# A change to a kernel

A Trainium2 kernel in raw Bass. Each change is traced through the code before it is run; then its result is given, and at the end why.

## The inputs

From the reference program:

~~~python
D_MODEL = 1024
BATCH = 1
SEQ = 256
DEPTH = 1
CHUNK = 128
N_SGU_GROUPS = 8
SGU_WIDTH = D_MODEL
SGU_GROUP_DIM = SGU_WIDTH // N_SGU_GROUPS
N_HEADS = 8
HEAD_DIM = 128
ATTN_WIDTH = N_HEADS * HEAD_DIM
Q_BLOCK = 128
D_FF = -(-8 * D_MODEL // (3 * 256)) * 256
EPS = 1e-6
_IN_SIZES = (SGU_WIDTH, SGU_WIDTH, ATTN_WIDTH, ATTN_WIDTH, ATTN_WIDTH, D_MODEL, D_MODEL, N_HEADS)
IN_WIDTH = sum(_IN_SIZES)
IN_SPLITS = tuple(int(s) for s in np.cumsum(_IN_SIZES)[:-1])
GRID_W = 64
N_MEM = 256
HEAD_DIM_2 = 64
MIX_WIDTH = D_MODEL
POOL_WIDTH = MIX_WIDTH // 4
POOL_WINDOWS = (2, 4, 8, 16)
POOL_GROUP = POOL_WIDTH // len(POOL_WINDOWS)
MLSTM_WIDTH = MIX_WIDTH // 4
MLSTM_HEADS = MLSTM_WIDTH // HEAD_DIM_2
MLSTM_CHUNK = 128
MLSTM_CONV = 5
ATTN_Q_WIDTH = MIX_WIDTH // 2
ATTN_Q_HEADS = ATTN_Q_WIDTH // HEAD_DIM_2
ATTN_KV_HEADS = ATTN_Q_HEADS // 4
ATTN_KV_WIDTH = ATTN_KV_HEADS * HEAD_DIM_2
ROPE_THETA = 10000.0
IN_COLS = sum(IN_SPLITS_2)
CA_HEADS = 4
N_EXPERTS = 16
def setup_inputs(seed=0):
    out = dict(first_inputs(seed))
    for name, value in second_inputs(seed + 1).items():
        if name != "x":
            out[name + "_2"] = value
    return out
def setup_inputs(seed=0):
    import zlib
    import numpy as np
    out = dict(_drawn_inputs(seed))
    spreads = {}
    factors = {'norm_mix_g_2': 2.904,
     'pool_scale_2': 4.181,
     'mlstm_norm_g_2': 6.765,
     'q_norm_g_2': 8.0,
     'k_norm_g_2': 8.0,
     'norm_mem_g_2': 8.0,
     'norm_ffn_g_2': 3.372}
    for name, (base, spread) in spreads.items():
        noise = np.random.default_rng([zlib.crc32(name.encode()), seed]).standard_normal(out[name].shape)
        drawn = base * np.exp(spread * noise) if base else spread * noise
        out[name] = jnp.asarray(drawn.astype(out[name].dtype))
    for name, factor in factors.items():
        out[name] = (out[name] * factor).astype(out[name].dtype)
    return out
~~~

## The kernel

This version passes the check below. Parts that the changes do not touch are left out, as marked.

~~~python
from contextlib import ExitStack
import numpy as np
import concourse.bass as bass
from concourse import mybir
F32 = mybir.dt.float32
F32R = mybir.dt.float32r
ALU = mybir.AluOpType
ACT = mybir.ActivationFunctionType
AX = mybir.AxisListType
P = 128
TOK, D = 256, 1024
TT = TOK // P
KT = D // P
NC = 512
# ... lines 15 to 33 left out
DN_SLOTS = EFF // NC
# ... lines 35 to 92 left out
def build(nc, A, out):
    ctx = ExitStack()
    with ctx:
# ... lines 96 to 98 left out
        def sig(name):
            if name not in sems:
                sems[name] = ctx.enter_context(nc.semaphore(name))
            return sems[name]
# ... lines 103 to 115 left out
        junkA = sb("junkA", NC)
# ... lines 117 to 185 left out
        RQ = xn_b[:, 0:1280].rearrange("p (t i n) -> p t i n", t=TT, n=P)
# ... lines 187 to 193 left out
        SQ4 = [sb_b[:, 0:D], junkA[:, :], vs_b[:, 0:NC]]
        P3 = vs_b[:, :].rearrange("p (h t k) -> p h t k", h=4, t=TT)
        PT3 = xn_b[:, 0:2048].rearrange("p (h k q) -> p h k q", h=4, k=2)
        QT = big[:, 0:2048].rearrange("p (h n) -> p h n", h=H1)
        KTt = big[:, 2048:4096].rearrange("p (h n) -> p h n", h=H1)
# ... lines 199 to 246 left out
        psA = ctx.enter_context(nc.psum_tensor("psA", [P, 4, NC], F32))
        psB = ctx.enter_context(nc.psum_tensor("psB", [P, 4, NC], F32))
# ... lines 249 to 258 left out
        def add(name, parts, halves=None):
# ... lines 260 to 273 left out
        def add_cols(name, w, c0, n=NC, halves=None):
            src = k_major(w)
            h = KT // 2
            add(name, [(lambda s, a=a: s[:, 0:KT * n].rearrange("p (k n) -> p k n", k=KT)[:, a:a + h, :],
                        src[:, a:a + h, c0:c0 + n]) for a in (0, h)], halves)
        def add_rows(name, w, k0, nk, halves=None):
            src = k_major(w)
            h = nk // 2
            add(name, [(lambda s, a=a: s.rearrange("p (k n) -> p k n", k=4)[:, a:a + h, :],
                        src[:, k0 + a:k0 + a + h, :]) for a in (0, h)], halves)
        w_in, w_in2 = A["w_in"][0], A["w_in_2"][0]
        for name in ("vs", "u", "ga", "q", "k", "va", "gb"):
            for c in range(2):
                add_cols(f"{name}{c}", w_in, W1[name] + c * NC, halves="cols" if name in ("q", "k") else NC)
        for c in range(2):
            add_cols(f"wout{c}", A["w_out"][0], c * NC, halves=NC)
        add_cols("wkv0", A["ca_wkv_2"][0], 0)
        for c in range(N_GU):
            add(f"gu{c}", [(lambda s, o=o: s.rearrange("p (k n) -> p k n", k=KT)[:, :, o:o + GU],
# ... lines 293 to 296 left out
        add_cols("wkv1", A["ca_wkv_2"][0], NC)
        add_cols("mqk", w_in2, W2["mq"], halves="cols")
        add_cols("mvo", w_in2, W2["mv"], halves=NC)
        add_cols("aq", w_in2, W2["aq"], halves=NC)
        add("akvup", [(lambda s, o=o: s.rearrange("p (k n) -> p k n", k=KT)[:, :, o:o + 256],
                       k_major(w_in2)[:, :, c0:c0 + 256]) for o, c0 in ((0, W2["ak"]), (256, W2["up"]))], halves=NC)
        for c in range(2):
            w = A["w_out_2"][0][:, c * NC:(c + 1) * NC]
            add(f"wout2{c}", [(lambda s: s.rearrange("p (k n) -> p k n", k=KT)[:, 0:4, :], k_major(w)[:, 0:4, :])] +
# ... lines 306 to 331 left out
        def after_slot(eng, name):
            if name in pieces:
                eng.wait_ge(sig("piece_used"), pieces[name][-1][0] + 1)
            else:
                eng.wait_ge(sig("slot_used"), X_SLOTS + plain_no[name] + 1)
# ... lines 337 to 340 left out
        ROOTS = dict(n1=(R1, VV[:, 0:2], power[:, 0:2]), ln=MEAN, post1=MEAN, n2=MEAN, post2=MEAN, n3=MEAN,
# ... lines 342 to 367 left out
        def _(sp):
# ... lines 369 to 374 left out
            def load(i):
                if i >= SLOTS:
# ... lines 377 to 379 left out
                    else:
                        after_slot(sp, last)
                for b, (dst, src) in enumerate(plan[i]):
                    sp.dma_start(dst, src).then_inc(sig("first_half_loaded") if i + b == 0 else loaded_sem(i), 16)
# ... lines 384 to 415 left out
            after_slot(sp, "wout21")
            expert_load(4)
            after_slot(sp, "wq")
# ... lines 419 to 424 left out
            after_slot(sp, "wo")
# ... lines 426 to 437 left out
            for t in range(TT):
                for c in range(2):
                    sl = slice(c * NC, (c + 1) * NC)
# ... lines 441 to 444 left out
        def _(pe):
# ... lines 446 to 488 left out
            def feat_major_split(pair, name, tag=None, rows=(0, 1), feats=(0, 1)):
                for b in rows:
                    for f in feats:
                        for j, x, w, wait_x in passes(name, b, HTS, tag if f == 0 else None, count=(f == 0)):
                            for k in range(KT):
                                wait_x(k)
                                ins = pe.matmul(psA[:, 2 * pair + b, f * TOK:(f + 1) * TOK], w[:, k, f * P:(f + 1) * P], x[:, k, :],
                                                start=(j == 0 and k == 0), stop=(j == 2 and k == KT - 1))
                        if f == 1:
                            ins.then_inc(sig("piece_used"), 1)
            def feat_major_wide(ps, name, tag=None):
                for b in range(2):
                    n, view = pieces[name][b]
                    if b == 0:
                        assert where[name] == used[0], name
                        used[0] += 1
                    elif name == "gu0":
                        pe.wait_ge(sig("mk_ready"), 2)
                    hi, lo = (part[n % 2].rearrange("p (k n) -> p k n", k=KT) for part in (W_HI, W_LO))
                    for f in range(2):
                        dst = ps[:, 2 * b + f, :]
                        fs = slice(f * P, (f + 1) * P)
                        if f == 0:
                            pe.wait_ge(sig("hi_ready"), n + 1)
                        if tag and b == 0 and f == 0:
                            for i, x_ready in enumerate(("xh_ready", "xl_ready")):
                                for k in range(KT):
                                    pe.wait_ge(sig(x_ready), SPLIT_TURNS.index(tag) * 4 + k // 2 + 1)
                                    pe.matmul(dst[:, i * TOK:(i + 1) * TOK], hi[:, k, fs], HTS[i][:, k, :],
                                              start=(i == 0 and k == 0), stop=False, skip_group_check=True)
                        else:
                            for k in range(KT):
                                pe.matmul(dst, hi[:, k, fs], HTW[:, k, :], start=(k == 0), stop=False, skip_group_check=True)
                        if f == 0:
                            pe.wait_ge(*lo_signal(n))
                        for k in range(KT):
                            ins = pe.matmul(dst[:, 0:TOK], lo[:, k, fs], HTS[0][:, k, :], start=False, stop=(k == KT - 1),
                                            skip_group_check=True)
                    ins.then_inc(sig("piece_used"), 1)
# ... lines 528 to 547 left out
                        ins = pe.transpose(psB[:, k // 2, (k % 2) * TOK + t * P:(k % 2) * TOK + (t + 1) * P],
                                           src[:, t, k * P:(k + 1) * P], ident)
                        if t == TT - 1 and k % 2 == 1:
                            ins.then_inc(sig("turned"), 1)
            def turn_tile(tag, ps, t, x_ready):
                for k in range(KT):
                    pe.wait_ge(sig(x_ready), 2 * t + k // (KT // 2) + 1)
                    ins = pe.transpose(ps[:, k // 2, (k % 2) * TOK + t * P:(k % 2) * TOK + (t + 1) * P],
                                       X[:, t, k * P:(k + 1) * P], ident)
                    if k % 2 == 1 and t == 1:
                        ins.then_inc(sig("turned"), 1)
            pe.wait_ge(sig("ident_vecs_loaded"), 16 * 2)
            pe.transpose(psA[:, 0, 0:NROW], VROWS, C("ident", NROW, NROW)).then_inc(sig("cols_tr"), 1)
            keep_warm(psA[:, 1, 0:P], 3, ident)
            transposes("n1", X)
            keep_warm(psA[:, 1, :], 2, X[:, 0, 0:NC])
            pe.wait_ge(sig("cols_ready"), 1)
            tok_major_split(0, "vs0", tag="n1")
            tok_major_split(1, "vs1")
            pe.wait_ge(sig("gates_split"), 2)
            gate_product(WF, H1, psB)
            pe.wait_ge(sig("consts_loaded"), 16 * 2)
            pe.wait_ge(sig("rows_normed"), TT)
            for t in range(TT):
                ins = pe.matmul(psB[:, 1, t * P:(t + 1) * P], C("ones"), DG[:, t, :], start=True, stop=True)
            ins.then_inc(sig("f_mm"), 1)
            for c in range(2):
                pe.wait_ge(sig("vs_gelu"), c + 1)
                tok_major_split(c, f"u{c}")
            pe.wait_ge(sig("wT_ready"), 1)
            pe.wait_ge(sig("vln_ready"), TT)
            for t in range(TT):
                for g in range(H1):
                    ins = pe.matmul(psB[:, 2 * t + g // 4, (g % 4) * P:(g % 4 + 1) * P], WT[:, g, :],
                                    VS[:, t, g * P:(g + 1) * P], start=True, stop=True)
                ins.then_inc(sig("mix_mm"), 1)
            for c in range(2):
# ... lines 585 to 595 stand in the diff
                    if grp == 0:
                        pe.wait_ge(sig("ya_mix"), TT)
                        pe.wait_ge(sig("consts_rounded"), 1)
                        pe.wait_ge(sig("c_ready"), 1)
                        pe.wait_ge(sig("k_ready"), 1)
                        pe.wait_ge(sig("q_ready"), 1)
                    else:
                        pe.wait_ge(sig("p1_exp"), 4)
                        pe.wait_ge(sig("k_ready"), 2)
                    for t in range(TT):
                        n = (t + 1) * P
                        o = t * P
                        pe.matmul(psB[:, b, o:o + n], QT[:, h, t * P:(t + 1) * P], KTt[:, h, 0:n], start=True, stop=False)
                        pe.matmul(psB[:, b, o:o + n], R("sel", P, P, h * P), c_pair[:, 0:n], start=False, stop=False)
                        ins = pe.matmul(psB[:, b, o + t * P:o + n], R("ident"), R("neg_gt"), start=False, stop=True)
                ins.then_inc(sig("s1_mm"), 1)
            def turn1(grp):
                pe.wait_ge(sig("p1_exp"), 8)
                if grp == 1:
                    pe.wait_ge(sig("pt1_ready"), 1)
                    pe.wait_ge(sig("yb_ready"), 1)
                for b in range(4):
                    h = 4 * grp + b
                    for j in range(3):
                        ins = pe.transpose(psB[:, b, j * P:(j + 1) * P], PB[:, h, j * P:(j + 1) * P], ident)
                ins.then_inc(sig("pt1_tr"), 1)
            def values1(grp):
                pe.wait_ge(sig("pt1_ready"), grp + 1)
                for b in range(4):
                    h = 4 * grp + b
                    o = (b % 2) * TOK
                    v = [VA[:, t, h * P:(h + 1) * P] for t in range(TT)]
                    pe.matmul(psB[:, 2 + b // 2, o:o + P], PTb[:, b, 0:P], v[0], start=True, stop=True)
                    pe.matmul(psB[:, 2 + b // 2, o + P:o + 2 * P], PTb[:, b, P:2 * P], v[0], start=True, stop=False)
# ... lines 630 to 635 stand in the diff
            turn1(0)
            pe.wait_ge(sig("va_ready"), 1)
            tok_major_split(0, "gb0")
            values1(0)
            pe.wait_ge(sig("va_ready"), 2)
            tok_major_split(1, "gb1")
            turn1(1)
            pe.wait_ge(sig("pt1_ready"), 2)
            transposes("mg", YA, ("yb_ready", 1), range(0, KT // 2))
            values1(1)
            pe.wait_ge(sig("gb_sig"), 2)
            tok_major_split(0, "wout0", "mg", rows=(0,))
            transposes("mg", YA, ("yb_ready", 2), range(KT // 2, KT))
            tok_major_split(0, "wout0", "mg", rows=(1,))
            tok_major_split(1, "wout1")
            pe.wait_ge(sig("mem_loaded"), 16)
            w = cols_of("wkv0")
            for f in range(CA_H):
                if f == 2:
                    pe.wait_ge(sig("x1_ready"), 1)
                if f == CA_H - 1:
                    pe.wait_ge(sig("mk_ready"), 1)
                    transposes("n2", XN)
                for k in range(KT):
                    ins = pe.matmul((psB[:, 2, :], psA[:, 3, :])[f // 2][:, (f % 2) * TOK:(f % 2 + 1) * TOK], w[:, k, f * P:(f + 1) * P],
                                    MEMT[:, k, :], start=(k == 0), stop=(k == KT - 1))
                if f == 1:
                    ins.then_inc(sig("mk_mm"), 1)
            done(ins)
            for c in range(N_GU):
                if c == 1:
                    pe.wait_ge(sig("mk_ready"), 2)
                elif c > 1:
                    pe.wait_ge(sig("hf_ready"), c - 1)
                feat_major_wide((psA, psB)[c % 2], f"gu{c}", tag="n2" if c == 0 else None)
            pe.wait_ge(sig("hf_ready"), N_GU - 1)
            for i in range(0, FFT, 4):
                name = f"down{i // 4}"
                for b in range(len(pieces[name])):
                    ks = range(i + 2 * b, i + 2 * b + 2)
                    pe.wait_ge(sig("hf_ready"), ks[-1] // 2 + 1)
                    for j, x, w, _ in passes(name, b, HFS):
                        for k in ks:
                            for t in range(TT):
                                for c in range(2):
                                    ins = pe.matmul(psB[:, 2 * c + t, :], x[:, k, t * P:(t + 1) * P], w[:, k - ks[0], c * NC:(c + 1) * NC],
# ... lines 682 to 695 left out
            feat_major_split(1, "mqk", rows=(0,), feats=(0,))
# ... lines 697 to 700 left out
            feat_major_split(1, "mqk", rows=(0,), feats=(1,))
            feat_major_split(1, "mqk", rows=(1,))
# ... lines 703 to 866 left out
            def residual_sum(c, t, half):
                sl = slice(half * TOK, (half + 1) * TOK)
                return pe.matmul(psA[:, 2 * c + t, sl], ident, X[:, t, c * NC + sl.start:c * NC + sl.stop], start=(half == 0), stop=(half == 1),
# ... lines 870 to 900 left out
            def ca_out(h):
# ... lines 902 to 911 left out
                for t in range(TT):
                    for c in range(2):
                        for j, (x, w) in enumerate(((OCS[0], w_hi), (OCS[1], w_hi), (OCS[0], w_lo))):
                            ins = pe.matmul(psB[:, 2 * c + t, :], x[:, h, t * P:(t + 1) * P], w[:, h % 2, c * NC:(c + 1) * NC],
# ... lines 916 to 993 left out
            def expert_pair(e=None):
                for q in range(BODY):
# ... lines 996 to 1005 left out
                    for k in range(GU_SLOTS):
# ... lines 1007 to 1012 left out
                        for o in range(2):
                            for j in range(4):
                                ins = pe.matmul(psB[32 * j:32 * j + 32, o, :], XC[:, k, :],
                                                w[:, o * EFF + j * NC:o * EFF + (j + 1) * NC],
# ... lines 1017 to 1037 left out
                    for j in range(DN_SLOTS):
                        if end and j > 0:
                            keep_warm(psB[:, 3, :], 2)
                        for c2 in range(2):
                            if c2 == 0 or end and j == DN_SLOTS - 1:
                                w = expert_slot(GU_SLOTS + j, c2 if end and j == DN_SLOTS - 1 else None)
                            for n in range(2):
                                for r in range(2):
                                    c = 2 * c2 + r
                                    g = 2 * n + r
                                    ins = pe.matmul(psB[32 * g:32 * g + 32, 2, :], HTE[:, c, 32 * j:32 * j + 32],
                                                    w[:, c * D + n * NC:c * D + (n + 1) * NC],
# ... lines 1050 to 1061 left out
        def _(act):
            a = nc.scalar
            def tile_copies(tag, t, dst):
                for b in range(0, 4, 2):
                    act.wait_ge(sig("turned"), turn_no(tag, max(b, 2 - 2 * t), t))
                    a.copy(dst[:, 2 * b:2 * b + 2, t * P:(t + 1) * P],
                           turned_last(t, b).rearrange("p (k n) -> p k n", k=2)).then_inc(sig("hT_act"), 1)
            SQ5 = [XN[:, 0, :], XN[:, 1, 0:NC], XN[:, 1, NC:D]]
            def stream_square(x_ready, i, junk):
                t, c0, n = ((0, 0, D), (1, 0, NC), (1, NC, NC))[i]
                act.wait_ge(sig(x_ready), i + 2)
                a.activation(junk[i], X[:, t, c0:c0 + n], ACT.Square, accum_out=SS[:, i:i + 1]).then_inc(sig("squares"), 1)
            def split_hi(name, b=None):
                for n, view in pieces[name] if b is None else pieces[name][b:b + 1]:
                    i = where[name]
                    if n == 0:
                        act.wait_ge(sig("first_half_loaded"), 16)
                    else:
                        act.wait_ge(loaded_sem(i), loaded_no(i))
                    if n >= 2:
                        act.wait_ge(sig("piece_used"), n - 1)
                    a.copy(W_HI[n % 2].rearrange("p (k n) -> p k n", k=view.shape[1]), view).then_inc(sig("hi_ready"), 1)
            def operand_hi(tag, row=None, banks=range(4), dst=HTS):
                for b in banks:
                    act.wait_ge(sig("turned"), turn_no(tag, b))
                    for k in (2 * b, 2 * b + 1):
                        src = psB[:, b, (k % 2) * TOK:(k % 2 + 1) * TOK]
                        scale = 1.0 if row is None else cols[:, row + k:row + k + 1]
                        ins = a.activation(dst[0][:, k, :], src, ACT.Copy, scale=scale)
                    ins.then_inc(sig("xh_ready"), 1)
            def square(tag, src):
                ins = a.activation(XN[:, 0, :], src, ACT.Square, accum_out=SS[:, 0:1])
                ins.then_inc(sig("squares"), 1)
            act.wait_ge(sig("x0_loaded"), 16)
            square("n1", X[:, 0, :])
            act.wait_ge(sig("cols_ready"), 1)
            operand_hi("n1", ROW["mix_pre_g"], banks=(0, 1))
            split_hi("vs0", 0)
            operand_hi("n1", ROW["mix_pre_g"], banks=(2, 3))
            split_hi("vs0", 1)
            def from_pair(c, name, dst, func, signal):
                after_slot(act, f"{name}{c}")
                for t in range(TT):
                    ins = a.activation(dst[:, t, c * NC:(c + 1) * NC], psA[:, 2 * c + t, :], func, scale=R1[:, t:t + 1])
                ins.then_inc(sig(signal), 1)
            split_hi("vs1")
            act.wait_ge(sig("root_ready"), 1)
            from_pair(0, "vs", VS, ACT.Gelu_apprx_tanh, "vs_gelu")
            split_hi("u0")
            from_pair(1, "vs", VS, ACT.Gelu_apprx_tanh, "vs_gelu")
            act.wait_ge(sig("rounded_loaded"), 16)
            a.copy(round_r[:, 0:NROUND], ROUND_IN)
            a.copy(R("ident"), ident).then_inc(sig("consts_rounded"), 1)
            act.wait_ge(sig("z1_ready"), 1)
            ze, zl = (xn_b[0:H1, i * TOK:(i + 1) * TOK] for i in (1, 2))
            a.activation(ze, ze, ACT.Exp, scale=-1.0).then_inc(sig("z1_exp"), 1)
            act.wait_ge(sig("z1_exp"), 1)
            a.activation(zl, ze, ACT.Ln, bias=1.0).then_inc(sig("z1_ln"), 1)
            split_hi("u1")
            from_pair(0, "u", YA, ACT.Gelu_apprx_tanh, "u_gelu")
            split_hi("ga0")
            from_pair(1, "u", YA, ACT.Gelu_apprx_tanh, "u_gelu")
            split_hi("ga1")
# ... lines 1125 to 1134 stand in the diff
                    h = 4 * grp + b
                    for t in range(TT):
                        o, n = t * P, (t + 1) * P
                        ins = a.activation(PB[:, h, o:o + n], psB[:, b, o:o + n], ACT.Exp,
                                           bias=NM[:, 8 * t + h:8 * t + h + 1], accum_out=LS[:, 8 * t + h:8 * t + h + 1])
                    ins.then_inc(sig("p1_exp"), 1)
            def turned1(grp):
                act.wait_ge(sig("pt1_tr"), grp + 1)
                a.copy(PTb[:, :, :], psB[:, :, 0:3 * P]).then_inc(sig("pt1_ready"), 1)
            exp1(0)
            split_hi("va1")
            exp1(1)
            split_hi("gb0")
            turned1(0)
            split_hi("gb1")
            act.wait_ge(sig("yag_ready"), 2)
            from_pair(0, "gb", SG, ACT.Sigmoid, "gb_sig")
            split_hi("wout0")
            act.wait_ge(sig("pv1_mm"), 1)
            turned1(1)
            operand_hi("mg", banks=(0, 1))
            from_pair(1, "gb", SG, ACT.Sigmoid, "gb_sig")
            operand_hi("mg", banks=(2, 3))
            split_hi("wout1")
            def post_squares(c):
                after_slot(act, f"wout{c}")
                for t in range(TT):
                    ins = a.activation(junkA[:, :], psA[:, 2 * c + t, :], ACT.Square, accum_out=SS[:, 2 * c + t:2 * c + t + 1])
                    ins.then_inc(sig("post_squares"), 1)
                    act.wait_ge(sig("post_squares"), 2 * c + t + 1)
            post_squares(0)
            split_hi("gu0", 0)
            post_squares(1)
            split_hi("gu0", 1)
            def keep_keys(i, ps):
                a.copy(KmT[:, 2 * i:2 * i + 2, :], ps.rearrange("p (f n) -> p f n", f=2)).then_inc(sig("mk_ready"), 1)
            act.wait_ge(sig("x1_ready"), 1)
            square("n2", X[:, 0, :])
            act.wait_ge(sig("mk_mm"), 1)
            act.wait_ge(sig("yb_ready"), 2)
            keep_keys(0, psB[:, 2, :])
            operand_hi("n2", ROW["ffn_pre_g"])
            after_slot(act, "wkv0")
            keep_keys(1, psA[:, 3, :])
            for c in range(N_GU):
                ps, sil = (psA, psB)[c % 2], SIL[:, c % 2, :, :]
                act.wait_ge(sig("piece_used"), pieces[f"gu{c}"][0][0] + 1)
                if c >= 2:
                    act.wait_ge(sig("hf_ready"), c - 1)
                a.copy(sil, ps[:, 0:2, TOK:NC]).then_inc(sig("silu_ready"), 1)
                split_hi(f"gu{c + 1}" if c + 1 < N_GU else "down0", 0)
# ... lines 1186 to 1190 left out
                a.copy(UPS, ps[:, 2:4, TOK:NC]).then_inc(sig("silu_ready"), 1)
                split_hi(f"gu{c + 1}" if c + 1 < N_GU else "down0", 1)
            for i in range(4, FFT, 4):
                split_hi(f"down{i // 4}")
            after_slot(act, DOWN_LAST)
# ... lines 1196 to 1200 left out
            split_hi("mqk")
            operand_hi("n3", ROW["norm_mix_g_2"])
            after_slot(act, "wkv1")
            a.copy(Vm, psA[:, 2:4, :]).then_inc(sig("mvm_ready"), 1)
            act.wait_ge(sig("gate_mm"), 1)
            a.copy(GT, psA[0:16, 0, 0:TOK]).then_inc(sig("gates_copied"), 1)
            def taps(b):
                act.wait_ge(sig("piece_used"), pieces["mqk"][b][0] + 1)
                act.wait_ge(sig("cq_zero"), 1)
                a.copy(CQ[:, 2 * b:2 * b + 2, 2:2 + TOK], psA[:, 2 + b, :].rearrange("p (f n) -> p f n", f=2)).then_inc(sig("mqk_ready"), 1)
# ... lines 1211 to 1220 left out
            split_hi("mvo", 0)
            taps(1)
            split_hi("mvo", 1)
# ... lines 1224 to 1226 left out
            split_hi("aq", 0)
# ... lines 1228 to 1235 left out
            after_slot(act, "mvo")
            a.copy(VM[:, :, :, 0:ML_D], psA[:, 0:2, 0:256].rearrange("p t (h d) -> p t h d", d=ML_D))
            a.copy(OG, psA[:, 0:2, 256:512]).then_inc(sig("mvo_ready"), 1)
# ... lines 1239 to 1251 left out
            split_hi("aq", 1)
            split_hi("akvup", 0)
            ml_exp(2)
            ml_exp(3)
            after_slot(act, "aq")
# ... lines 1257 to 1260 left out
            split_hi("akvup", 1)
            act.wait_ge(sig("mvo_ready"), 1)
            a.activation(OG, OG, ACT.Sigmoid).then_inc(sig("mvo_ready"), 1)
            after_slot(act, "akvup")
            a.copy(QK[:, :, AT_H:AT_H + AT_KV, :], psA[:, 2:4, 0:P].rearrange("p t (h d) -> p t h d", d=AT_D)).then_inc(sig("akvup_ready"), 1)
            a.copy(UP, psA[:, 2:4, 2 * P:4 * P]).then_inc(sig("akvup_ready"), 1)
            a.copy(AV, psA[:, 2:4, P:2 * P]).then_inc(sig("akvup_ready"), 1)
            act.wait_ge(sig("pool_mm"), 1)
            for i in range(2):
                ins = a.copy(PD[:, 2 * i:2 * i + 2, :], (psA[0:64, 0, :], psB[0:64, 3, :])[i].rearrange("p (f n) -> p f n", f=2))
# ... lines 1271 to 1273 left out
            a.copy(QT2, psB[:, 0:2, :].rearrange("p b (f n) -> p (b f) n", f=2))
            a.copy(KT2, psB[:, 2, 0:TOK]).then_inc(sig("qk2_ready"), 1)
# ... lines 1276 to 1291 left out
            def at_turned(i):
                for g in range(AT_KV):
# ... lines 1294 to 1296 left out
                    a.copy(PT2[:, g, :, :], psB[:, 2 + g, :].rearrange("p (k q) -> p k q", k=2)).then_inc(sig("pt2_ready"), 1)
            def at_out(i):
                act.wait_ge(sig("pv2_mm"), i + 1)
                a.copy(YT[:, 4 + i, :], psB[:, 2, 0:TOK]).then_inc(sig("yt_ready"), 1)
# ... lines 1301 to 1312 left out
            a.copy(YT[:, 2:4, :], psB[:, 0, :].rearrange("p (f n) -> p f n", f=2)).then_inc(sig("yt_ready"), 1)
            split_hi("wq")
# ... lines 1315 to 1317 left out
            operand_hi("n4", ROW["norm_mem_g_2"], dst=HT4)
            stream_square("x3_ready", 2, SQ4)
            def ca_queries(f):
# ... lines 1321 to 1324 left out
                a.copy(QC[:, f, :], psA[:, f, 0:TOK]).then_inc(sig("qc_ready"), 1)
# ... lines 1326 to 1332 left out
            def ca_turned(h):
                act.wait_ge(sig("pt3_tr"), h + 1)
                a.copy(PT3[:, h, :, :], psA[:, 2 + h % 2, :].rearrange("p (k q) -> p k q", k=2)).then_inc(sig("pt3_ready"), 1)
            def ca_out(h):
                act.wait_ge(sig("pv3_mm"), h + 1)
                a.copy(OCS[0][:, h, :], psA[:, h % 2, 0:TOK]).then_inc(sig("oc_ready"), 1)
            ca_queries(0)
            ca_queries(1)
            split_hi("wo", 0)
# ... lines 1342 to 1352 left out
            split_hi("wo", 1)
# ... lines 1354 to 1368 left out
            def expert_pair(e=None):
                for q in range(BODY):
# ... lines 1371 to 1373 left out
                    a.copy(HTE, psB[:, 3, :].rearrange("p (c n) -> p c n", c=4)).then_inc(sig("e_hte"), 1)
# ... lines 1375 to 1384 left out
            for c in range(2):
                y = XN[:, 0, c * NC:(c + 1) * NC]
                a.activation(y, y, ACT.Copy, scale=RR[:, 0:1]).then_inc(sig("y0_ready"), 1)
        @block.gpsimd
        def _(pool):
            def root(name):
                dst, src, half = ROOTS[name]
                pool.wait_ge(sig("mean_ready"), list(ROOTS).index(name) + 1)
                nc.gpsimd.tensor_tensor(dst, src, half, ALU.pow).then_inc(sig("root_ready"), 1)
# ... lines 1394 to 1413 left out
            after_slot(pool, DOWN_LAST)
            pool.dma_start(aux[:, 0:2048], A["band"]).then_inc(sig("band_loaded"), 16)
            def split_lo(name, b=None):
                for n, view in pieces[name] if b is None else pieces[name][b:b + 1]:
                    shape = dict(k=view.shape[1])
                    pool.wait_ge(sig("hi_ready"), n + 1)
                    nc.gpsimd.tensor_tensor(W_LO[n % 2].rearrange("p (k n) -> p k n", **shape), view,
                                            W_HI[n % 2].bitcast(F32).rearrange("p (k n) -> p k n", **shape), ALU.subtract).then_inc(lo_signal(n)[0], 1)
            root("post2")
            root("n3")
            split_lo("mqk")
# ... lines 1425 to 1430 left out
        def _(dve):
            v = nc.vector
            chain = [0]
            def link(ins):
                chain[0] += 1
                ins.then_inc(sig("dve_chain"), 1)
                dve.wait_ge(sig("dve_chain"), chain[0])
# ... lines 1438 to 1440 left out
            def norm_rows(tag):
                link(v.tensor_tensor_reduce(XN[:, 1, :], X[:, 1, :], X[:, 1, :], 1.0, 0.0, ALU.mult, ALU.add, SS[:, 1:2]))
                dve.wait_ge(sig("squares"), NORMS.index(tag) + 1)
                root(v.tensor_scalar(VV[:, 0:2], SS[:, 0:2], 1.0 / D, EPS, ALU.mult, ALU.add), tag)
                for t in range(TT):
                    v.tensor_scalar(XN[:, t, :], X[:, t, :], RR[:, t:t + 1], None, ALU.mult).then_inc(sig("rows_normed"), 1)
            def split_lo(name, b=None):
                for n, view in pieces[name] if b is None else pieces[name][b:b + 1]:
                    shape = dict(k=view.shape[1])
                    dve.wait_ge(sig("hi_ready"), n + 1)
                    v.tensor_tensor(W_LO[n % 2].rearrange("p (k n) -> p k n", **shape), view,
                                    W_HI[n % 2].bitcast(F32).rearrange("p (k n) -> p k n", **shape), ALU.subtract).then_inc(sig("lo_ready"), 1)
            def operand_lo(tag, row=None, banks=range(4), dst=HTS):
                for b in banks:
                    dve.wait_ge(sig("xh_ready"), SPLIT_TURNS.index(tag) * 4 + b + 1)
                    for k in (2 * b, 2 * b + 1):
                        src = psB[:, b, (k % 2) * TOK:(k % 2 + 1) * TOK]
                        hi = dst[0][:, k, :].bitcast(F32)
                        if row is None:
                            ins = v.tensor_tensor(dst[1][:, k, :], src, hi, ALU.subtract)
                        else:
                            ins = v.scalar_tensor_tensor(dst[1][:, k, :], src, cols[:, row + k:row + k + 1], hi, ALU.mult, ALU.subtract)
                    ins.then_inc(sig("xl_ready"), 1)
            def post_norm(n, ps, g, halves, loaded, done_name):
                dve.wait_ge(sig("gain_loaded"), 16 * loaded)
                for c in range(2):
                    after_slot(dve, halves[c])
                    for t in range(TT):
                        dve.wait_ge(sig("post_squares"), 4 * (n - 1) + 2 * c + t + 1)
                        ins = v.tensor_tensor(XN[:, t, c * NC:(c + 1) * NC], ps[:, 2 * c + t, :], g[:, c * NC:(c + 1) * NC], ALU.mult)
                link(v.tensor_tensor(VV[:, 0:2], SS[:, 0:2], SS[:, 2:4], ALU.add))
                root(v.tensor_scalar(VV[:, 0:2], VV[:, 0:2], 1.0 / D, EPS, ALU.mult, ALU.add), f"post{n}")
                for t in range(TT):
                    ins = v.scalar_tensor_tensor(X[:, t, :], XN[:, t, :], RR[:, t:t + 1], X[:, t, :], ALU.mult, ALU.add)
# ... lines 1475 to 1483 left out
            link(v.tensor_tensor_reduce(XN[:, 1, :], X[:, 1, :], X[:, 1, :], 1.0, 0.0, ALU.mult, ALU.add, SS[:, 1:2]))
            dve.wait_ge(sig("squares"), 1)
            v.tensor_scalar(VV[:, 0:2], SS[:, 0:2], 1.0 / D, EPS, ALU.mult, ALU.add).then_inc(sig("mean_ready"), 1)
            operand_lo("n1", ROW["mix_pre_g"], banks=(0, 1))
            split_lo("vs0", 0)
            operand_lo("n1", ROW["mix_pre_g"], banks=(2, 3))
            split_lo("vs0", 1)
# ... lines 1491 to 1493 left out
            split_lo("vs1")
# ... lines 1495 to 1501 left out
            split_lo("u0")
# ... lines 1503 to 1506 left out
            link(v.tensor_scalar(z, z, bf_col[:, 0:1], None, ALU.add))
            v.scalar_tensor_tensor(ze, z, -1.0, z, ALU.mult, ALU.max).then_inc(sig("z1_ready"), 1)
            dve.wait_ge(sig("vs_gelu"), 2)
            for t in range(TT):
                for c in range(2):
                    ins = v.bn_stats(BN[:, t, c, :], VS[:, t, c * NC:(c + 1) * NC])
            link(ins)
            for t in range(TT):
                ins = v.bn_aggr(MV[:, t, :], BN[:, t, :, :].rearrange("p c s -> p (c s)"))
            link(ins)
            root(v.tensor_scalar(VV[:, 0:2], MV[:, :, 1], EPS, None, ALU.add), "ln")
            split_lo("u1", 0)
            dve.wait_ge(sig("gain_loaded"), 16 * 2)
            for t in range(TT):
                link(v.scalar_tensor_tensor(VS[:, t, :], VS[:, t, :], MV[:, t, 0:1], gain[:, 0:D], ALU.subtract, ALU.mult))
                v.tensor_scalar(VS[:, t, :], VS[:, t, :], RR[:, t:t + 1], None, ALU.mult).then_inc(sig("vln_ready"), 1)
            split_lo("u1", 1)
            dve.wait_ge(sig("z1_ln"), 1)
            link(v.tensor_scalar(z, z, 0.0, None, ALU.min))
            link(v.tensor_tensor(z, zl, z, ALU.subtract))
            link(v.tensor_tensor_scan(CN, z, z, 0.0, ALU.add, ALU.max))
            link(v.tensor_copy(c_pair[0:H1, :], CN))
            v.tensor_tensor(c_pair[LO_ROW:PAIR_ROWS, :], CN, c_pair[0:H1, :].bitcast(F32), ALU.subtract).then_inc(sig("c_ready"), 1)
            split_lo("ga0", 0)
            split_lo("ga0", 1)
            for t in range(TT):
                dve.wait_ge(sig("mix_mm"), t + 1)
                dve.wait_ge(sig("u_gelu"), 2)
                for g in range(H1):
                    r = ROW["b_spatial"] + g
                    ya = YA[:, t, g * P:(g + 1) * P]
                    ins = v.scalar_tensor_tensor(ya, psB[:, 2 * t + g // 4, (g % 4) * P:(g % 4 + 1) * P], cols[:, r:r + 1], ya,
                                                 ALU.add, ALU.mult)
                ins.then_inc(sig("ya_mix"), 1)
                split_lo("ga1", t)
            for c in range(2):
                dve.wait_ge(sig("ya_mix"), TT)
                dve.wait_ge(sig("ga_sig"), c + 1)
                sl = slice(c * NC, (c + 1) * NC)
                v.tensor_tensor(YA[:, :, sl], YA[:, :, sl], SG[:, :, sl], ALU.mult).then_inc(sig("yag_ready"), 1)
# ... lines 1547 to 1560 stand in the diff
                    ins = v.tensor_reduce(NM[:, 8 * t + 4 * grp:8 * t + 4 * grp + 4], psB[:, :, t * P:t * P + (t + 1) * P], AX.X, ALU.max, negate=True)
                ins.then_inc(sig("nm1_ready"), 1)
            def copy_va(c):
                after_slot(dve, f"va{c}")
                for t in range(TT):
                    ins = v.tensor_scalar(VA[:, t, c * NC:(c + 1) * NC], psA[:, 2 * c + t, :], R1[:, t:t + 1], None, ALU.mult)
                ins.then_inc(sig("va_ready"), 1)
            def gated(grp):
                dve.wait_ge(sig("pv1_mm"), grp + 1)
                dve.wait_ge(sig("gb_sig"), grp + 1)
                for b in range(4):
                    h = 4 * grp + b
                    for t in range(TT):
                        g = SG[:, t, h * P:(h + 1) * P]
                        ins = v.scalar_tensor_tensor(g, psB[:, 2 + b // 2, (b % 2) * TOK + t * P:(b % 2) * TOK + (t + 1) * P],
                                                     NM[:, 8 * t + h:8 * t + h + 1], g, ALU.mult, ALU.mult)
                link(ins)
# ... lines 1578 to 1585 stand in the diff
            max1(1)
            split_lo("gb0")
            copy_va(1)
            dve.wait_ge(sig("p1_exp"), 8)
            link(v.reciprocal(NM, LS))
            split_lo("gb1")
            gated(0)
            split_lo("wout0")
            operand_lo("mg", banks=(0, 1))
            gated(1)
            operand_lo("mg", banks=(2, 3))
            split_lo("wout1")
            split_lo("gu0", 0)
            post_norm(1, psA, gain2, ("wout0", "wout1"), 2, "x1_ready")
            norm_rows("n2")
            split_lo("gu0", 1)
            operand_lo("n2", ROW["ffn_pre_g"])
            for c in range(N_GU):
                ps, hid = (psA, psB)[c % 2], SIL[:, c % 2, :, :]
                dve.wait_ge(sig("silu_ready"), 3 * c + 1)
                v.tensor_tensor(hid, hid, ps[:, 0:2, 0:TOK], ALU.add).then_inc(sig("gate_summed"), 1)
                split_lo(f"gu{c + 1}" if c + 1 < N_GU else "down0", 0)
                dve.wait_ge(sig("silu_ready"), 3 * c + 3)
                link(v.tensor_tensor(UPS, UPS, ps[:, 2:4, 0:TOK], ALU.add))
                link(v.tensor_tensor(hid, hid, UPS, ALU.mult))
                hi, lo = (part[:, 2 * c:2 * c + 2, :] for part in HFS)
                link(v.tensor_copy(hi, hid))
                v.tensor_tensor(lo, hid, hi.bitcast(F32), ALU.subtract).then_inc(sig("hf_ready"), 1)
                split_lo(f"gu{c + 1}" if c + 1 < N_GU else "down0", 1)
            for i in range(4, FFT, 4):
                split_lo(f"down{i // 4}")
            post_norm(2, psB, gain[:, 0:D], (DOWN_LAST, DOWN_LAST), 3, "x2_ready")
            norm_rows("n3")
            operand_lo("n3", ROW["norm_mix_g_2"])
            w = WR[:, :, 0:NE]
            g = cols[:, ROW["norm_ffn_g_2"]:ROW["norm_ffn_g_2"] + KT]
            v.tensor_tensor(w, w, g.rearrange("p (k a) -> p k a", a=1).to_broadcast([P, KT, NE]), ALU.mult).then_inc(sig("wr_ready"), 1)
# ... lines 1623 to 1628 left out
            link(v.tensor_tensor(gz, psB[:, 1, 0:32].rearrange("p (t h) -> p t h", t=TT),
                                 gb_bc.rearrange("p (a h) -> p a h", a=1).to_broadcast([P, TT, 16]), ALU.add))
# ... lines 1631 to 1639 left out
            def conv(b):
                dve.wait_ge(sig("first_tap"), b + 1)
                for j in range(1, CONV):
                    for c in (2 * b, 2 * b + 1):
                        r = ROW["mlstm_conv_w_2"] + j * 4 + c
                        ins = v.scalar_tensor_tensor(QM[:, c, :], CQ[:, c, j:j + TOK], cols[:, r:r + 1], QM[:, c, :], ALU.mult, ALU.add)
# ... lines 1646 to 1649 left out
            split_lo("mvo", 0)
# ... lines 1651 to 1660 left out
            split_lo("mvo", 1)
# ... lines 1662 to 1664 left out
            split_lo("aq", 0)
# ... lines 1666 to 1684 left out
            split_lo("aq", 1)
# ... lines 1686 to 1689 left out
            split_lo("akvup", 0)
            ml_keep(2)
            ml_keep(3)
            def rope(pr, even, odd, cs, RTv):
                for par, outs in enumerate((even, odd)):
                    v.tensor_tensor(RTv[0], pr[0], cs[par], ALU.mult)
                    link(v.tensor_tensor(RTv[1], pr[1], cs[1 - par], ALU.mult))
                    op = ALU.subtract if par == 0 else ALU.add
# ... lines 1698 to 1701 left out
            after_slot(dve, "aq")
# ... lines 1703 to 1707 left out
            for t in range(TT):
                dve.wait_ge(sig("q2_squares"), t + 1)
                ins = v.tensor_reduce(VV[:, 10 * t:10 * t + AT_H], RQ[:, t, 0:4, :].rearrange("p i (g d) -> p (i g) d", d=AT_D), AX.X, ALU.add)
            ins.then_inc(sig("aq_ready"), 1)
            dve.wait_ge(sig("aq_ready"), 1)
            v.tensor_scalar(VV_T[:, :, 0:AT_H], VV_T[:, :, 0:AT_H], 1.0 / AT_D, EPS, ALU.mult, ALU.add).then_inc(sig("mean_ready"), 1)
            dve.wait_ge(sig("aq_gained"), 2)
            for t in range(TT):
# ... lines 1716 to 1720 left out
                if t == 0:
                    split_lo("akvup", 1)
# ... lines 1723 to 1731 left out
            for t in range(TT):
                ins = v.tensor_reduce(VV[:, 10 * t + AT_H:10 * t + 10], RQ[:, t, 4, :].rearrange("p (g d) -> p g d", d=AT_D), AX.X, ALU.add)
            link(ins)
            v.tensor_scalar(VV_T[:, :, AT_H:10], VV_T[:, :, AT_H:10], 1.0 / AT_D, EPS, ALU.mult, ALU.add).then_inc(sig("mean_ready"), 1)
            for t in range(TT):
                pr = QK[:, t, AT_H:AT_H + AT_KV, :].rearrange("p h (n two) -> p h n two", two=2)
                cs = [C(nm, 32, P, 32 * t).rearrange("p (a n) -> p a n", a=1).to_broadcast([P, AT_KV, 32]) for nm in ("cos", "sin")]
                keys = [[(RQ[:, t, 4, :].rearrange("p (g n two) -> p g n two", g=2, two=2)[:, :, :, par], lambda a: a)] for par in range(2)]
                rope([pr[:, :, :, i] for i in range(2)], keys[0], keys[1], cs, [RT[:, i, AT_H:10, :] for i in range(2)])
# ... lines 1741 to 1762 left out
            def ml_out(step):
# ... lines 1764 to 1776 left out
                elif step == 2:
                    for t in range(TT):
                        ins = v.tensor_tensor(YM[:, t, :].rearrange("p (h d) -> p h d", d=64), OM[:, :, 0, t, 0:64], OM[:, :, 1, t, 0:64], ALU.add)
                    link(ins)
                    link(v.tensor_tensor(sq, ey, ey, ALU.mult))
                elif step == 3:
                    link(v.tensor_reduce(MLV[:, 0:8], sq, AX.X, ALU.add))
                    v.tensor_scalar(MLV[:, 0:8], MLV[:, 0:8], 1.0 / ML_D, EPS, ALU.mult, ALU.add).then_inc(sig("mean_ready"), 1)
# ... lines 1785 to 1798 left out
            split_lo("wq")
            def tile_copies(tag, t, dst):
                for b in range(1, 4, 2):
                    dve.wait_ge(sig("turned"), turn_no(tag, max(b, 3 - 2 * t), t))
                    v.tensor_copy(dst[:, 2 * b:2 * b + 2, t * P:(t + 1) * P],
                                  turned_last(t, b).rearrange("p (k n) -> p k n", k=2)).then_inc(sig("hT_dve"), 1)
            def residual_root(tag):
                dve.wait_ge(sig("squares"), 3 + 3 * (tag == "n5") + 3)
                link(v.tensor_tensor(SS[:, 1:2], SS[:, 1:2], SS[:, 2:3], ALU.add))
                root(v.tensor_scalar(VV[:, 0:2], SS[:, 0:2], 1.0 / D, EPS, ALU.mult, ALU.add), tag)
            for t in range(TT):
                for c in range(2):
                    if t == 0:
                        dve.wait_ge(sig("tile_mm"), c + 1)
                    else:
                        after_slot(dve, f"wout2{c}")
                    sl = slice(c * NC, (c + 1) * NC)
                    v.tensor_tensor(X[:, t, sl], X[:, t, sl], psA[:, 2 * c + t, :], ALU.add).then_inc(sig("x3_ready"), 1)
            operand_lo("n4", ROW["norm_mem_g_2"], dst=HT4)
# ... lines 1818 to 1830 left out
            split_lo("wo", 0)
# ... lines 1832 to 1838 left out
            split_lo("wo", 1)
            ca_rest(2)
            ca_rest(3)
            for t in range(TT):
                for c in range(2):
                    if 2 * t + c < 3:
                        dve.wait_ge(sig("tile_mm"), 2 + 2 * t + c + 1)
                    else:
                        after_slot(dve, "wo")
                    sl = slice(c * NC, (c + 1) * NC)
                    v.tensor_tensor(X[:, t, sl], X[:, t, sl], psB[:, 2 * c + t, :], ALU.add).then_inc(sig("x4_ready"), 1)
# ... lines 1850 to 1918 left out
            for i, (c, t) in enumerate(LAST_SUMS):
                dve.wait_ge(sig("post_squares"), 8 + i + 1)
                if c == 1:
                    link(v.tensor_tensor(VV[:, t:t + 1], SS[:, i - 1:i], SS[:, i:i + 1], ALU.add))
                    v.tensor_scalar(VV[:, t:t + 1], VV[:, t:t + 1], 1.0 / D, EPS, ALU.mult, ALU.add).then_inc(sig("mean_ready"), 1)
                sl = slice(c * NC, (c + 1) * NC)
# ... lines 1925 to 1929 left out
            for c in range(2):
                y = XN[:, 1, c * NC:(c + 1) * NC]
# ... lines 1932 to 1956 left out
~~~

## The check

Each version is built for the chip and then run in the instruction-level simulator with its race detector on. The run must end, and the outputs must be finite and agree with the reference within bounds. A version can fail by a data race, a semaphore race, a deadlock, NaN or inf, wrong values, a read of memory that it has not written, or a refusal by the build. The simulator fills memory that was never written with NaN and refuses most reads of bytes that still belong to an earlier tile. The race detector takes semaphore waits and drains, with what follows from them, as order. Queue order serves between TensorE's matmuls and transposes, except in the row-tile case below; on another engine it does not order a compute instruction's write after an earlier compute instruction's read, whatever the distance. It also counts as data races, when nothing orders them, two engines on one PSUM bank and 32-partition quadrant, reads included; two matmuls from different row tiles of one tiling mode into one bank and quadrant; and two Pool instructions in which different Q7 cores both read or both write the same 16 partitions, the cores being counted from each operand's start partition. A wait on an engine's compute instruction covers its earlier compute instructions. Most reads of SBUF or PSUM bytes last written under another tensor's name are refused, padding included.

## Change 1, to the kernel above

~~~diff
--- before.py
+++ after.py
@@ -585,11 +585,14 @@
                 pe.wait_ge(sig("u_gelu"), c + 1)
                 tok_major_split(c, f"ga{c}")
             for c in range(2):
-                pe.wait_ge(sig("ga_sig"), c + 1)
-                feat_major_split(c, f"q{c}")
+                if c == 0:
+                    pe.wait_ge(sig("ya_mix"), TT)
+                else:
+                    pe.wait_ge(sig("ga_sig"), 2)
+                feat_major_wide((psB, psA)[c], f"q{c}")
             for c in range(2):
                 pe.wait_ge(sig("q_ready"), c + 1)
-                feat_major_split(c, f"k{c}")
+                feat_major_wide((psB, psA)[c], f"k{c}")
             def scores1(grp):
                 for b in range(4):
                     h = 4 * grp + b
@@ -630,6 +633,7 @@
                     ins = pe.matmul(psB[:, 2 + b // 2, o + P:o + 2 * P], PTb[:, b, 2 * P:3 * P], v[1], start=False, stop=True)
                 ins.then_inc(sig("pv1_mm"), 1)
             scores1(0)
+            pe.wait_ge(sig("k_ready"), 2)
             tok_major_split(0, "va0")
             scores1(1)
             tok_major_split(1, "va1")
@@ -1125,10 +1129,21 @@
             from_pair(0, "ga", SG, ACT.Sigmoid, "ga_sig")
             split_hi("q0")
             from_pair(1, "ga", SG, ACT.Sigmoid, "ga_sig")
-            split_hi("q1")
-            split_hi("k0")
-            split_hi("k1")
-            split_hi("va0")
+            def part_of(name, c, dst):
+                after_slot(act, f"{name}{c}")
+                a.copy(dst[:, 4 * c:4 * c + 4, :], (psB, psA)[c][:, :, TOK:NC]).then_inc(sig("part_copied"), 1)
+            split_hi("q1", 0)
+            part_of("q", 0, QT)
+            split_hi("q1", 1)
+            split_hi("k0", 0)
+            part_of("q", 1, QT)
+            split_hi("k0", 1)
+            split_hi("k1", 0)
+            part_of("k", 0, KTt)
+            split_hi("k1", 1)
+            split_hi("va0", 0)
+            part_of("k", 1, KTt)
+            split_hi("va0", 1)
             def exp1(grp):
                 act.wait_ge(sig("nm1_ready"), grp + 1)
                 for b in range(4):
@@ -1547,14 +1562,16 @@
                 split_lo(f"q{c}")
             per_token = RB.rearrange("p (a n) -> p a n", a=1).to_broadcast([P, 4, TOK])
             for c in range(2):
-                after_slot(dve, f"q{c}")
-                v.scalar_tensor_tensor(QT[:, 4 * c:4 * c + 4, :], psA[:, 2 * c:2 * c + 2, :].rearrange("p b (f n) -> p (b f) n", f=2),
-                                       P ** -0.5, per_token, ALU.mult, ALU.mult).then_inc(sig("q_ready"), 1)
+                dve.wait_ge(sig("part_copied"), c + 1)
+                q = QT[:, 4 * c:4 * c + 4, :]
+                link(v.tensor_tensor(q, q, (psB, psA)[c][:, :, 0:TOK], ALU.add))
+                v.scalar_tensor_tensor(q, q, P ** -0.5, per_token, ALU.mult, ALU.mult).then_inc(sig("q_ready"), 1)
                 split_lo(f"k{c}")
             def copy_k(c):
-                after_slot(dve, f"k{c}")
-                v.tensor_tensor(KTt[:, 4 * c:4 * c + 4, :], psA[:, 2 * c:2 * c + 2, :].rearrange("p b (f n) -> p (b f) n", f=2),
-                                per_token, ALU.mult).then_inc(sig("k_ready"), 1)
+                dve.wait_ge(sig("part_copied"), 2 + c + 1)
+                keys = KTt[:, 4 * c:4 * c + 4, :]
+                link(v.tensor_tensor(keys, keys, (psB, psA)[c][:, :, 0:TOK], ALU.add))
+                v.tensor_tensor(keys, keys, per_token, ALU.mult).then_inc(sig("k_ready"), 1)
             def max1(grp):
                 dve.wait_ge(sig("s1_mm"), grp + 1)
                 for t in range(TT):
@@ -1578,8 +1595,9 @@
                 sl = slice(grp * NC, (grp + 1) * NC)
                 v.tensor_tensor(YA[:, :, sl], YA[:, :, sl], SG[:, :, sl], ALU.add).then_inc(sig("yb_ready"), 1)
             copy_k(0)
-            split_lo("va0")
+            split_lo("va0", 0)
             copy_k(1)
+            split_lo("va0", 1)
             max1(0)
             split_lo("va1")
             copy_va(0)
~~~

### Trace

1. Hunks in order.
 - PE: q0 and k0 go to all four banks of psB, q1 and k1 to all four banks of psA, through `feat_major_wide`. q0 waits `ya_mix` TT, q1 waits `ga_sig` 2, and k keeps `q_ready` c+1.
 - PE: `pe.wait_ge(sig("k_ready"), 2)` is added before `va0`.
 - ACT: the four `split_hi` calls are cut into pieces. `part_of` copies columns 256:512 of each bank into QT or KTt and increments `part_copied`.
 - DVE: q and k wait `part_copied`, add columns 0:256 in place, then scale in place.
 - DVE: `split_lo("va0")` is cut into two pieces around `copy_k(1)`.

2. Arithmetic of the wide form. `halves="cols"` with `w[:, k, f * P:(f + 1) * P]` gives two 256-column pieces per name, hence two features per piece. In `feat_major_wide`, bank 2b+f gets `hi` times HTW over 512 columns, `start=(k == 0)`, then `lo` times HTS[0] added into columns 0:256. With no tag, f=0 takes the else branch. Columns 0:256 hold hi·xh + lo·xh and 256:512 hold hi·xl, the three products of the split form. Is the head order kept? Bank 2b+f is feature 2b+f, so `QT[:, 4*c:4*c+4, :]` against `psB[:, :, 0:TOK]` matches head by head. Each start covers its whole bank, so no open group in that bank loses its bits. The printed body and `HTW` are the ones that gu1 onwards uses; the definition of HTW is left out.

3. Operand readiness. x of n1 was awaited by `vs0`. `hi_ready` n+1 and `lo_signal(n)` are awaited at f=0 and hold for f=1. `piece_used` rises once per piece b, after its f=1. The extra `mk_ready` wait is only for the name gu0. `used[0]` rises at b=0 and the assertion compares the name's place; the body of `passes` is left out, though gu0 already follows names counted elsewhere.

4. Can q0 hit psB while something reads it? The mix matmuls filled psB; their reader is DVE, whose last instruction per t increments `ya_mix`. TT=2 covers both halves. The mix matmuls precede q0 on PE, so earlier users were already past. Closed by `pe.wait_ge(sig("ya_mix"), TT)`.

5. Can q1 hit psA? Its banks 0 to 3 were read by `from_pair(0,"ga")` and `from_pair(1,"ga")`; `ga_sig` 2 covers both. For k0 in psB: `q_ready` 1 comes from the scaling after the linked add, and that add followed `part_copied` 1. So ACT's and DVE's reads of psB are both done. For k1 in psA, `q_ready` 2 does the same.

6. Scores in psB: group 0 waits `k_ready` 1, after both reads of k0. The next PE writes into psA, `va0` banks 0 and 1, would overwrite k1; the added `k_ready` 2 covers ACT and DVE there. `va1` comes later on PE. Group 1 scores wait `p1_exp` 4 and `k_ready` 2. ACT and DVE never read one of these banks together: DVE waits for `part_copied` before the add.

7. Does `part_copied` confuse its increments? Only ACT raises it, in the order q0, q1, k0, k1, and the waits are 1, 2, 3, 4. The ScalarE queue is strict FIFO by the Trainium skill's PSUM page, and each value has one meaning.

8. Deadlock, walked by hand. Call q0's pieces n, n+1; q1 n+2, n+3; k0 n+4, n+5; k1 n+6, n+7; va0 n+8 and up.
 - ACT `split_hi("q1",0)` waits `piece_used` n+1, so q0's piece 0 used. Its lo comes from DVE's `split_lo(f"q{c}")` at c=0, after `ga_sig` 1.
 - `part_of("q",0)` waits n+2: both q0 pieces, whose hi came before. Then q1 piece 1 is split, and DVE's `split_lo q1` can finish; its `ga_sig` 2 came earlier on ACT.
 - PE q1 needs only `ga_sig` 2 and these splits. `k0,0` waits n+3; `part_of("q",1)` waits n+4; `k0,1` waits n+4.
 - DVE meanwhile waits `part_copied` 1, raises `q_ready` 1, and splits k0 after both hi pieces, none of which wait on DVE's later work.
 - Then `part_copied` 2, `q_ready` 2, `split_lo k1`. That needs `k1,1`, which sits after `part_of("k",0)`, waiting n+6. PE k0 needs `q_ready` 1 and k0's lo, both already issued.
 - `copy_k(0)` takes `part_copied` 3. `split_lo("va0",0)` needs `va0,0` hi, after k1's piece 0; PE k1 needs `q_ready` 2 and k1's lo, both earlier on DVE.
 - `part_of("k",1)` waits n+8, giving `part_copied` 4 and `copy_k(1)`, hence `k_ready` 2. `va0,1` follows.
 - PE: scores 0 needs `k_ready` 1; its wait for 2 needs nothing from max1. `max1(0)` stands after `split_lo("va0",1)`, whose hi waits only for k1's piece 1. No cycle appears.

9. Had `split_lo("va0")` stayed whole, would it have blocked? Its second piece needs hi after `part_of("k",1)`, which needs no later DVE work; the cut only starts `copy_k(1)` sooner. It is harmless.

10. Splitting buffers: `W_HI[n % 2]` is rewritten after `piece_used` n-1, thus after piece n-2 was consumed; DVE read it earlier for lo, which PE awaited. W_LO is written after `hi_ready` n+1, which carries the same order.

11. SBUF: does ACT's new write to QT race with an older user of `big`? q0's completion contains its lo from DVE, which follows `ga_sig` 1 and `ya_mix`, and PE's mix matmuls. Thus earlier ACT, DVE and PE work is ordered before the copy. KTt is later still. Other names over `big` are left out.

12. In-place DVE work: the add reads q after `part_copied`, the scaling follows `link`, which waits `dve_chain`. No stale read and no unordered write remains. PE reads QT and KTt after `q_ready` and `k_ready`; for heads 4 to 7, `k_ready` 2 follows `q_ready` 2 on DVE, so waiting for it covers q1's scaling.

13. Legality: the adds take one PSUM and one SBUF input, within VectorE's one PSUM tensor. `per_token` is [P,4,TOK], as the outputs are. ACT reads four PSUM banks at once, as `turned1` does.

14. Values: is q now rounded more often? If `big` is float32r, the part, the sum and the scaled result are each rounded, where before only the last was. The part is a small correction, so its rounding is negligible; the sum adds one rounding of the size already present. The dtype of `big` and the bounds are left out. DVE reads q without `bitcast(F32)`, while other lines bitcast split halves; whether the builder objects is not shown, and the Trainium skill does not state such a rule.

15. Weighing: no fault met on waits, banks or order. The riskiest new access is `va0` writing psA after k1 took all four banks; `pe.wait_ge(sig("k_ready"), 2)` closes it. What remains is the additional rounding and the operand dtype. The forecast is a pass.

Verdict before the run: it passes the check (chance of passing: 84 in 100).

### Result

The version passed the check. It also gave the right result on a Trainium2 chip.

## Why change 1 passed

A near version failed with a data race:

~~~text
PsumBankConflict: PSUM bank conflict (core 0): PE WRITE(psA) and the earlier Activation READ(psA) both use PSUM bank 0, partitions 0-31, and nothing orders them: the earlier instruction is Activation instruction #51 and engine PE is only synchronized with Activation instructions through #49.
Prior Instruction I-4793 : ACT TensorCopy wait:S[piece_used]>=20 out=[dt.float32@arena_set+23552:[[45136, 128], [1, 1024]]] in=[dt.float32@psA_set+256:[[2048, 128], [512, 4], [1, 256]]]  update:S[part_copied]++1
[cut]
~~~

From that version to this one:

~~~diff
--- before.py
+++ after.py
@@ -634,4 +634,5 @@
                 ins.then_inc(sig("pv1_mm"), 1)
             scores1(0)
+            pe.wait_ge(sig("k_ready"), 2)
             tok_major_split(0, "va0")
             scores1(1)
@@ -1132,13 +1133,15 @@
                 after_slot(act, f"{name}{c}")
                 a.copy(dst[:, 4 * c:4 * c + 4, :], (psB, psA)[c][:, :, TOK:NC]).then_inc(sig("part_copied"), 1)
-            split_hi("q1")
+            split_hi("q1", 0)
+            part_of("q", 0, QT)
+            split_hi("q1", 1)
             split_hi("k0", 0)
-            part_of("q", 0, QT)
+            part_of("q", 1, QT)
             split_hi("k0", 1)
             split_hi("k1", 0)
-            part_of("q", 1, QT)
+            part_of("k", 0, KTt)
             split_hi("k1", 1)
             split_hi("va0", 0)
-            part_of("k", 0, KTt)
+            part_of("k", 1, KTt)
             split_hi("va0", 1)
             def exp1(grp):
@@ -1154,5 +1157,4 @@
                 act.wait_ge(sig("pt1_tr"), grp + 1)
                 a.copy(PTb[:, :, :], psB[:, :, 0:3 * P]).then_inc(sig("pt1_ready"), 1)
-            part_of("k", 1, KTt)
             exp1(0)
             split_hi("va1")
@@ -1594,6 +1596,7 @@
                 v.tensor_tensor(YA[:, :, sl], YA[:, :, sl], SG[:, :, sl], ALU.add).then_inc(sig("yb_ready"), 1)
             copy_k(0)
-            split_lo("va0")
+            split_lo("va0", 0)
             copy_k(1)
+            split_lo("va0", 1)
             max1(0)
             split_lo("va1")
~~~

The easiest place to break is psA after k1. The change spreads k1 over all four psA banks, and ACT's `part_of("k", 1, KTt)` then reads columns 256:512 of each. The next PE write there is `tok_major_split(0, "va0")`. In this version `pe.wait_ge(sig("k_ready"), 2)` stands before it. That second increment comes from `copy_k(1)`, which waits `part_copied` 4 and links its own psA read first, so one wait covers both readers.

The near version lacks this wait, and it copies k1's part only just before `exp1(0)`. Its message shows a PE write to psA bank 0 unordered against Activation instruction #51, a copy from `psA_set+256` with four banks of 256 columns that increments `part_copied`: the form of `part_of` at c=1. Its wait, `piece_used` 20, is the one after k1, the tenth name of two pieces each, so the read is k1's part. It does not name the PE line, but `va0` is the first PE write to psA after k1.

The repair also brings the copy forward, though by the printed waits the added wait would not block without that: `part_of("k", 1, KTt)` moves ahead of `split_hi("va0", 1)`, and `split_lo("va0")` is cut around `copy_k(1)`. The deciding rule, two engines on one bank and quadrant must be ordered, comes from the message and the Trainium skill's PSUM page.

The trace in hindsight. The forecast was right. Step 6 decided it, with the line the near version lacks; step 8's walk finds no cycle.

Step 9 holds: with `split_lo("va0")` whole, its second piece would wait for a hi that stands after `part_of("k", 1, KTt)`, and that copy waits only for k1's pieces, whose lo DVE has written before, so it needs no later DVE work. Step 8's waits recount as n+1, n+2, n+3, n+4, n+4, and n+6 and n+8 for the k parts.

Step 14's doubts on rounding and on the missing bitcast are settled for this check by the pass; the chip run also gave the right result. Steps 2, 3, 11 and 14 rested partly on left-out lines.

To carry over. When a product is widened to more PSUM banks and a second engine begins reading them, check that the next TensorE write to any of those banks waits on a signal that covers both readers, and that the reader's queue place cannot block that signal.
